# A change to a kernel

A Trainium2 kernel in raw Bass. Each change is traced through the code before it is run; then its result is given, and at the end why.

## The inputs

From the reference program:

~~~python
D_MODEL = 1024
BATCH = 1
SEQ = 256
DEPTH = 2
DEC_BATCH = 8
DEC_SEQ = 8
PAST_LEN = 1024
PAGE_SIZE = 128
N_A = DEPTH // 2
N_B = DEPTH - N_A
HEAD_DIM = 64
H_A = D_MODEL // HEAD_DIM
H_B = D_MODEL // HEAD_DIM
D_FF = ((8 * D_MODEL // 3 + 255) // 256) * 256
LORA_W = 64
LORA_A = 64
LORA_V = 32
LORA_G = 128
ATTN_BLOCK = 128
RMS_EPS = 1e-6
LNX_EPS = 64e-5
kernel_name = 'rwkv7_fox_yoco_macaron_step'
~~~

The reference program's inputs, by name, type and shape:

~~~text
x_prompt: float32 [1, 256, 1024]
x_sample: float32 [8, 8, 1024]
cache_k: float32 [80, 128, 16, 64]
cache_v: float32 [80, 128, 16, 64]
cache_logf: float32 [80, 128, 16]
state_wkv: float32 [1, 8, 16, 64, 64]
state_shift: float32 [1, 8, 1024]
page_table: int32 [8, 8]
ffn_norm: float32 [2, 2, 1024]
ffn_w_in: float32 [2, 2, 1024, 5632]
ffn_w_out: float32 [2, 2, 2816, 1024]
mix_norm: float32 [2, 1024]
rw_mu: float32 [1, 6, 1024]
rw_w_rkv: float32 [1, 3, 1024, 1024]
rw_w0: float32 [1, 1024]
rw_w1: float32 [1, 1024, 64]
rw_w2: float32 [1, 64, 1024]
rw_a0: float32 [1, 1024]
rw_a1: float32 [1, 1024, 64]
rw_a2: float32 [1, 64, 1024]
rw_v0: float32 [0, 1024]
rw_v1: float32 [0, 1024, 32]
rw_v2: float32 [0, 32, 1024]
rw_g1: float32 [1, 1024, 128]
rw_g2: float32 [1, 128, 1024]
rw_k_k: float32 [1, 1024]
rw_k_a: float32 [1, 1024]
rw_r_k: float32 [1, 16, 64]
rw_lnx_w: float32 [1, 1024]
rw_lnx_b: float32 [1, 1024]
rw_w_o: float32 [1, 1024, 1024]
kv_norm: float32 [1024]
w_kv: float32 [1024, 2048]
k_norm: float32 [64]
w_f: float32 [1024, 16]
b_f: float32 [16]
fox_w_q: float32 [1, 1024, 1024]
fox_q_norm: float32 [1, 64]
fox_w_o: float32 [1, 1024, 1024]
~~~

## The kernel

This version passes the check below. Parts that the changes do not touch are left out, as marked.

~~~python
from contextlib import ExitStack
import numpy as np
import concourse.bass as bass
from concourse import mybir
P = 128
D = 1024
DT = D // P
TP, BS, TS = 256, 8, 64
T = TP + TS
QS = TS // BS
H, HD = 16, 64
HP = H // 2
FF = 2816
# ... lines 14 to 16 left out
C = 64
CHUNKS = T // C
# ... lines 19 to 32 left out
def plan_tiles():
    first, owner = {}, []
    def add(name, n, who="d"):
        first[name] = len(owner)
        owner.extend(who * n if len(who) == 1 else who)
# ... lines 38 to 64 left out
        for lv in levels(n):
# ... lines 66 to 84 left out
    for x in "BKV":
        add(f"tok{x}0", 1, "a")
    add("g2", DT, "a")
    inverse(0)
    for c in range(CHUNKS):
# ... lines 90 to 93 left out
        add(f"U{c}", 2, "a")
        if n < CHUNKS:
            add(f"Gb{n}", 2)
            add(f"tokV{n}", 1, "a")
            add(f"S{c}", 2)
        add(f"Y{c}", 2)
        if n < CHUNKS:
            if n == CHUNKS - 1:
                for b in range(BS - 2, BS):
                    add(f"state_in{b}", 1, "a")
                add("wkv_prompt", 2)
# ... lines 105 to 118 stand in the diff
    add("norm_kv", 1, "a")
    add("kk", DT)
    add("logf", 1)
    add("k_norm", 1, "a")
# ... lines 123 to 175 left out
def const_arrays():
    i = np.arange(P)
    head, tok = i // C, i % C
    same = (head[:, None] == head[None, :])
# ... lines 180 to 191 left out
    for lv in range(1, 5):
# ... lines 193 to 220 left out
    at, out = {}, []
    n = 0
    for name, a in m.items():
        at[name] = (n, n + a.shape[1])
# ... lines 225 to 227 left out
def build(nc, A, O):
    first, owner = plan_tiles()
    def tl(name, m):
        return first[name] + m if name in first else first[f"{name}.{m // 2}"] + m % 2
    at, const_np = const_arrays()
    N_CONST = const_np.shape[1]
    freed = {"d": [0], "a": [0]}
# ... lines 235 to 247 left out
    with ExitStack() as ctx:
# ... lines 249 to 251 left out
        def S(name):
            if name not in sems:
                sems[name] = ctx.enter_context(nc.semaphore(name))
            return sems[name]
# ... lines 256 to 270 left out
        ps = ctx.enter_context(nc.psum_tensor("ps", [P, 8, 512], F32))
# ... lines 272 to 280 left out
        def K(name):
            return const[:, at[name][0]:at[name][1]]
# ... lines 283 to 321 left out
        act_freed = S("act_freed_bank")
# ... lines 323 to 350 left out
        def buf(j, n=1):
            if j < 5:
                x = xn_f[:, j * 512:(j + n) * 512]
            elif j < 21:
                x = ring[:, (j - 5) // 8, (j - 5) % 8 * 512:((j - 5) % 8 + n) * 512]
            else:
                x = extra[:, (j - 21) * 512:(j - 21 + n) * 512]
            return x.rearrange("p (m c) -> p m c", m=HP)
        X_, D_, W_ = (buf(j) for j in (0, 3, 4))
        Z_ = sb("Z", [P, 512])[:, :].rearrange("p (m c) -> p m c", m=HP)
        center_r = sb("center_r", [P, P], F32R)[:, :]
        def by_head(j, n):
            x = buf(j, n)
# ... lines 364 to 376 stand in the diff
        state_in = [slot_(2)[:, SLAB + j * D:SLAB + (j + 1) * D] for j in range(2)]
        halves_of = [slice(0, HD), slice(HD, P)]
        def S0_(b):
            return A_(6 + b % 2)[:, :, b // 2 * C:(b // 2 + 1) * C]
# ... lines 381 to 388 left out
        Bc, Kc, Vc = ([x[:, c] for c in range(CHUNKS)] for x in by_chunk)
# ... lines 390 to 465 left out
        def _(sp):
            free_at = [None] * SLOTS
            def load(slot, pieces, frees):
                if free_at[slot]:
                    sp.wait_ge(*free_at[slot])
                for dst, src in pieces:
                    sp.dma_start(dst, src).then_inc(S(f"slab{slot}"), 16)
# ... lines 473 to 489 left out
            def load_ffn(n, between=None, G=None):
# ... lines 491 to 502 left out
                with sp.Fori(1, 5) as i:
                    for j in range(4):
                        sp.wait_ge(tile_done, i * 8 + (base - 8 + 2 * j + 2))
                        src = w[:, bass.ds(i * 512 + (j // 2 * 256 + j % 2 * FF), 256)]
# ... lines 507 to 533 left out
            def other_consts():
# ... lines 535 to 537 left out
                sp.dma_start(b_f[0:H, :], A["b_f"].rearrange("(h a) -> h a", a=1)).then_inc(S("wf_in"), 16)
# ... lines 539 to 549 left out
            def store_states(p):
                sp.wait_ge(act_freed, freed["a"][first[f"SS{p}"] + 2])
# ... lines 552 to 633 left out
            for i in range(6):
                t, g, j = first["y"] + i, i % 3, i // 3
                sp.wait_ge(*((act_freed, freed["a"][t + 1]) if i % 2 else (dve_freed, freed["d"][t + 1])))
                dst = O["y_prompt"][0, g * P:(g + 1) * P] if g < 2 else O["y_sample"].rearrange("b t d -> (b t) d")
# ... lines 638 to 641 left out
        def _(pe):
            def begin(t):
                if t >= 8:
                    who = owner[t - 8]
                    pe.wait_ge({"d": dve_freed, "a": act_freed}[who], freed[who][t - 7])
            def end(mm):
                mm.then_inc(tile_done, 1)
# ... lines 649 to 657 left out
            def act_done(t):
                pe.wait_ge(act_freed, freed["a"][t + 1])
# ... lines 660 to 942 left out
            def tokens(name, src, c):
                t = first[f"tok{name}{c}"]
                begin(t)
                x = src.rearrange("p m c -> p (m c)")
                for j in range(4):
                    mm = pe.transpose(ps[:, t % 8, j * P:(j + 1) * P], x[:, j * P:(j + 1) * P], ident)
                end(mm)
            def centred(c):
                t = first[f"yc{c}"]
                begin(t)
                dve_done(first[f"Y{c}"] + 1)
                out = bank(t).rearrange("p (m c) -> p m c", m=HP)
                if c == CHUNKS - 1:
                    end(mmul(out, K("center"), chunk(Yf, c)))
                else:
                    mmul(out, center_r, chunk(AR_(3), c), True, False)
                    end(mmul(out, center_r, chunk(AR_(9), c), False, True))
            def bonus_totals(c):
                t = first[f"bo{c}"]
                begin(t)
                pe.wait_ge(S("rk_ready"), c + 1)
                end(mmul(bank(t).rearrange("p (m c) -> p m c", m=HP), pair, chunk(bonus, c)))
            def variance(c):
                t = first[f"var{c}"]
                begin(t)
                pe.wait_ge(S("y_sq"), c + 1)
                for m in range(DT):
                    g, c0 = m % 4 * 32, 6 - m // 4 * 2
                    mm = mmul(ps[g:g + 32, t % 8, 0:C], K("sums")[:, c0:c0 + 32], y_sq[c][:, m, :], m < 4, m >= 4)
                end(mm)
# ... lines 973 to 981 left out
            def own_state(hf):
# ... lines 983 to 986 left out
                for q in range(4):
                    p = 4 * hf + q
                    for g in range(2):
                        for j in range(2):
                            cc, to = p * T + TP + (4 * g + j) * QS, q * P + g * C + j * QS
# ... lines 992 to 999 left out
            def own_pairs(pr, cc):
                return own[pr, :, cc:cc + 3 * QS].rearrange("p s (x i) -> p s x i", i=QS)[:, :, 0::2, :]
            def inverse(c):
                lvs, two = levels(c), c % 2
                DT = DT_[two]
                def removed(p, b_, q):
                    for i, pr in enumerate(halves_of):
# ... lines 1007 to 1012 left out
                for lv in lvs:
                    if lv == 1:
                        pe.wait_ge(S("D_ready"), c + 1)
                    halves(f"Z{c}_{lv}", removed,
                           lambda hf: dve_done(first[f"DD{c}_{lv - 1}"] + hf if lv > 1 else first[f"Gb{c}"] + 1))
                    if c and lv == 1:
                        centred(c - 1)
# ... lines 1020 to 1026 stand in the diff
                        states_in(2 * c + lv - 6)
                    halves(f"DD{c}_{lv}", joined_turned if lv == 5 else joined,
                           lambda hf: act_done(first[f"Z{c}_{lv}"] + hf),
                           lambda hf: pe.wait_ge(S("DT_turned"), turn_count[c, lv - 1] + hf) if lv > 1 else None)
                    if c and lv == 1:
                        variance(c - 1)
                    if c and lv == 2:
# ... lines 1034 to 1066 stand in the diff
                if name == "V":
                    dve_done(tl("v", DT - 1))
                tokens(name, src[0], 0)
            act_done(first["g1"])
            for m in range(DT):
                t = first["g2"] + m
                begin(t)
                end(pe.matmul(bank(t, T), g2[:, m * P:(m + 1) * P], root[:, :], start=True, stop=True))
            inverse(0)
            for c in range(CHUNKS):
                n, two = c + 1, c % 2
                sample = n == CHUNKS
                def heads(b_, q, lhsT, rhs, p, start):
                    for e, pr in enumerate(halves_of):
                        mm = mmul(o(b_, q)(pr), lhsT(2 * p + e), rhs(2 * p + e), start, True)
                    return mm
                def solve_rhs(p, b_, q):
                    def across(pr):
                        return o(b_, q)(halves_of[1 - halves_of.index(pr)])
# ... lines 1086 to 1112 left out
                def outputs_of_chunk():
                    for hf in range(2):
# ... lines 1115 to 1120 left out
                        else:
                            act_done(first[f"U{c}"] + hf)
                        for q in range(4):
                            p = 4 * hf + q
                            for e, pr in enumerate(halves_of):
                                mm = pe.matmul(ps[pr, t % 8, q * C:(q + 1) * C], UV[two][:, 2 * p + e, :],
                                               G[two][:, 2 * p + e, C:2 * C], start=alone, stop=True,
                                               skip_group_check=True)
                        end(mm)
                if not sample:
                    grams("b", n)
                    if c:
                        outputs_of_state()
                    tokens("V", Vc[n], n)
                    halves(f"S{c}", lambda p, b_, q: heads(b_, q, lambda h_: BK_tok[two][:, h_, :],
                                                          lambda h_: UV[two][:, h_, :], p, True),
# ... lines 1137 to 1143 stand in the diff
                        states_in(BS - 2)
                        states_in(BS - 1)
                        halves("wkv_prompt", lambda p, b_, q: both(o(b_, q), at_(S_[n % 2], p), eye2),
# ... lines 1147 to 1162 stand in the diff
            ffn(1)
            gemm("kk", x_hi["kv"], x_lo["kv"], xn_ready("kv"), "kv")
            t = first["logf"]
            begin(t)
            pe.wait_ge(S("wf_split"), 1)
            for n, (w, x) in enumerate(((wf_hi, x_hi["kv"]), (wf_hi, x_lo["kv"]), (wf_lo, x_hi["kv"]))):
                for k in range(DT):
                    mm = pe.matmul(ps[0:H, t % 8, 0:T], w[:, k, :], x[:, k, :],
                                   start=(n == k == 0), stop=(n == 2 and k == DT - 1))
            end(mm)
# ... lines 1173 to 1175 left out
            def to_tokens(name, src, ready):
# ... lines 1177 to 1208 left out
            mmul(bank(t, TS), K("selcol")[0:H, :], FT_[:, TP:T]).then_inc(tile_done, first["nf_rep"] - t)
# ... lines 1210 to 1266 left out
            def fox_scores(hd):
# ... lines 1268 to 1278 left out
                pe.matmul(ps[:, FOX, 0:P], q_f[pr, m, 0:P], kT[pr, m, 0:P], start=False, stop=False,
                          skip_group_check=True)
                pe.matmul(ps[:, FOX, P:3 * P], q_f[pr, m, P:2 * P], kT[pr, m, 0:2 * P], start=False, stop=True,
                          skip_group_check=True).then_inc(S("fox_scores"), 1)
# ... lines 1283 to 1501 left out
        def _(act):
            def filled(t):
                act.wait_ge(tile_done, t + 1)
            def hi(s):
                slot, k, value = slabs[s]
                act.wait_ge(S(f"slab{slot}"), value)
                act.activation(part(s, 1), raw(s), ACT.Copy).then_inc(S("w_hi"), 1)
# ... lines 1509 to 1518 left out
            def next_input(name, src, m):
                act.wait_ge(dve_freed, freed["d"][first[src] + m + 1])
# ... lines 1521 to 1523 left out
            def root_mean(name):
                t = first["norm_" + name]
                filled(t)
                act.activation(root[:, :], bank(t, T), ACT.Sqrt, bias=eps, scale=1.0 / D).then_inc(act_freed, 1)
# ... lines 1528 to 1533 left out
            def ffn(n):
                base, s0 = first[f"up{n}"], first_slab[f"up{n}"]
                d0 = freed["d"][base]
                def ups(i):
                    for j in range(4):
                        slot, _, value = slabs[s0 + j + 2]
                        act.wait_ge(S(f"slab{slot}"), i * 16 + value)
                        act.activation(part(s0 + j + 2, 1), raw(s0 + j + 2), ACT.Copy).then_inc(S("w_hi"), 1)
                        if i is peeled and j == 0 and n != 2:
                            root_mean(f"ffn{n}")
                        for mt in range(2):
# ... lines 1545 to 1548 left out
                            else:
                                act.wait_ge(dve_freed, i * 8 + (d0 + 2 * j + mt + 1))
                                f = 2 * (j // 2) + mt
                                act.activation(hid_hi[:, bass.ds(i * 4 + f, 1), :], hid[:, bass.ds(i * 4 + f, 1), :],
                                               ACT.Copy).then_inc(S("hid_hi"), 1)
# ... lines 1554 to 1586 left out
            act.activation(part(0, 1)[:, 0:4], raw(0)[:, 0:4], ACT.Copy).then_inc(S("first_hi"), 1)
            first_high(2)
            act.wait_ge(S(f"slab{slabs[0][0]}"), 16)
            act.activation(part(0, 1)[:, 4:8], raw(0)[:, 4:8], ACT.Copy).then_inc(S("w_hi"), 1)
# ... lines 1591 to 1598 left out
            act.activation(rms_col, bank(t, 3), ACT.Sqrt, bias=eps, scale=1.0 / D).then_inc(act_freed, 1)
            hi(first_slab["k"] + 1)
            def high_inputs(name):
                for m in range(DT):
                    act.wait_ge(S("xs_raw"), mixes.index(name) * DT + m + 1)
                    act.activation(xs_hi[name][:, m, :], A_(mix_buf[name])[:, m, :], ACT.Copy).then_inc(S("xs_hi"), 1)
# ... lines 1605 to 1607 left out
            act.activation(root[HD:P, :], ps[HD:P, first["wa1"] % 8, 0:T], ACT.Copy).then_inc(act_freed, 1)
            hi(first_slab["k"] + 2)
            for m in range(DT):
                for e, (out, bias) in enumerate(((A_(6), "rw_w0"), (A_(7), "rw_a0"))):
                    t = first["wa2"] + 2 * m + e
                    filled(t)
                    act.activation(out[:, m, :], bank(t, T), ACT.Sigmoid, bias=prm(bias, m)).then_inc(act_freed, 1)
# ... lines 1615 to 1622 left out
            def r_out(q):
                for m in (2 * q, 2 * q + 1):
                    filled(tl("r", m))
                    act.activation(Rf[:, m, :], bank(tl("r", m), T), ACT.Copy).then_inc(act_freed, 1)
# ... lines 1627 to 1649 left out
            act.activation(root[:, :], bank(first["g1"], T), ACT.Sigmoid).then_inc(act_freed, 1)
            def copy_halves(name, dst):
                for hf in range(2):
                    filled(first[name] + hf)
                    act.activation(dst[:, 4 * hf:4 * hf + 4, :],
                                   bank(first[name] + hf, 256).rearrange("p (m c) -> p m c", m=4), ACT.Copy
                                   ).then_inc(act_freed, 1)
            def copy_tokens(name, to):
                t = first[name]
                filled(t)
                for i, rows_ in enumerate(halves_of):
                    x = ps[rows_, t % 8, :].rearrange("p (q e c) -> p q e c", q=4, e=2)
                    for e in range(2):
                        ins = act.activation(to(i, e), x[:, :, e, :], ACT.Copy)
                ins.then_inc(act_freed, 1)
            def own_half(dst):
                return lambda i, e: dst[halves_of[e], 2 * i + e:H:4, :]
            def other_half(dst):
                return lambda i, e: dst[halves_of[1 - e], 2 * i + e:H:4, :]
            def by_pair(dst):
                return lambda i, e: dst[halves_of[e], i:HP:2, :]
            def copy_removals(c):
                def bank_half(hf, e):
                    return ps[halves_of[1 - e], (first[f"U{c}"] + hf) % 8, 0:256].rearrange("p (m c) -> p m c", m=4)
                for hf in range(2):
                    filled(first[f"U{c}"] + hf)
                    for e in range(2):
                        ins = act.activation(UV[c % 2][halves_of[1 - e], 8 * hf + e:8 * hf + 8:2, :], bank_half(hf, e),
# ... lines 1678 to 1687 stand in the diff
            def copy_removed(c, lv):
                for hf in range(2):
                    t = first[f"Z{c}_{lv}"] + hf
                    filled(t)
# ... lines 1692 to 1694 left out
                    act.activation(z, x, ACT.Copy).then_inc(act_freed, 1)
            def copy_state(b):
                t = first[f"state_in{b}"]
                filled(t)
                act.activation(S0_(b), bank(t).rearrange("p (m i) -> p m i", m=HP), ACT.Copy).then_inc(act_freed, 1)
            def centred(c):
                t = first[f"yc{c}"]
                filled(t)
                yc = bank(t).rearrange("p (m c) -> p m c", m=HP)
                act.activation(y_sq[c], yc, ACT.Square).then_inc(S("y_sq"), 1)
                act.activation(chunk(Yf, c), yc, ACT.Copy).then_inc(act_freed, 1)
            def deviation(c):
                filled(first[f"var{c}"])
                act.activation(rn_, bank(first[f"var{c}"], C), ACT.Sqrt, bias=eps_ln, scale=1.0 / HD
                               ).then_inc(act_freed, 1)
            def affine(c, m0=0, m1=DT):
                act.wait_ge(S("y_scaled"), 4 * c + 4)
                for m in range(m0, m1):
                    act.activation(chunk(Yf, c)[:, m, :], chunk(Yf, c)[:, m, :], ACT.Identity,
                                   scale=prm("rw_lnx_w", m), bias=prm("rw_lnx_b", m)).then_inc(S("y_affine"), 1)
            def wo_high(c):
                act.wait_ge(S("wo_raw"), c + 1)
                act.activation(chunk(AR_(3), c), chunk(Yf, c), ACT.Copy).then_inc(S("wo_hi"), 1)
            def own_state(hf):
                for e, pr in enumerate(halves_of):
                    t = first[f"own_state{hf}"] + e
                    filled(t)
                    for x, rows_ in enumerate(halves_of):
                        src = ps[rows_, t % 8, :].rearrange("p (y s x c) -> p s y x c", s=2, x=2, c=2 * QS)
                        dst = own_TY[pr, :, 4 * hf:4 * hf + 4, :].rearrange("p s m (g x c) -> p s (m g) x c", g=2, x=2)
                        ins = act.activation(dst[:, :, :, x, :], src[:, :, :, x, :], ACT.Copy)
                    ins.then_inc(act_freed, 1)
            def inverse(c):
                for lv in levels(c):
                    copy_removed(c, lv)
                    if c and lv == 1:
# ... lines 1731 to 1737 stand in the diff
                        copy_tokens(f"tokK{c}", own_half(BK_tok[c % 2]))
                    elif c and lv > 3:
                        copy_state(2 * c + lv - 6)
                    if c and lv == 1:
                        deviation(c - 1)
                    if c and lv == 4:
                        affine(c - 1, 0, 4)
                    if c and lv == 5:
                        affine(c - 1, 4)
            unit_blocks(0)
            unit_blocks(1)
            copy_tokens("tokB0", other_half(BK_tok[0]))
            copy_tokens("tokK0", own_half(BK_tok[0]))
            copy_tokens("tokV0", own_half(UV[0]))
            for m in range(DT):
                filled(first["g2"] + m)
                act.activation(gf[:, m, :], bank(first["g2"] + m, T), ACT.Copy).then_inc(act_freed, 1)
            inverse(0)
            for c in range(CHUNKS):
                n = c + 1
                copy_halves(f"X{c}", X_)
# ... lines 1759 to 1766 stand in the diff
                        filled(first[f"Y{c}"] + hf)
                        act.activation(chunk(AR_(3), c)[:, 4 * hf:4 * hf + 4, :],
                                       bank(first[f"Y{c}"] + hf, 256).rearrange("p (m c) -> p m c", m=4), ACT.Copy
                                       ).then_inc(S("y_hi"), 1)
# ... lines 1771 to 1773 left out
                        copy_state(BS - 2)
                        copy_state(BS - 1)
                    inverse(n)
                if n == CHUNKS - 1:
# ... lines 1778 to 1783 stand in the diff
                for g in range(2):
                    t = first[f"SS{p}"] + g
# ... lines 1786 to 1798 stand in the diff
            act.wait_ge(S("wf_in"), 32)
            act.wait_ge(dve_freed, freed["d"][first["wo"] + DT])
            act.activation(wf_hi, w_f, ACT.Copy).then_inc(S("wf_hi"), 1)
            ffn(1)
            def head_roots(name, src_name, src, dst, sq_sem, norm_name, ahead=4, out=None, before_root=None):
                for q in range(4):
# ... lines 1805 to 1808 left out
                    for m in (2 * q, 2 * q + 1):
                        act.wait_ge(dve_freed, freed["d"][first[src_name] + m + 1])
                        act.activation(dst[:, m, :], src[:, m, :], ACT.Square).then_inc(S(sq_sem), 1)
# ... lines 1812 to 1814 left out
                to = sg[:, 0, :] if out is None else out
                act.activation(to, bank(first[name], to.shape[1]), ACT.Sqrt, bias=eps,
                               scale=1.0 / HD).then_inc(act_freed, 1)
# ... lines 1818 to 1824 left out
            for g, n in ((0, P), (1, P), (2, TS)):
                for j in range(2):
                    t = first["v_tok"] + 2 * g + j
                    filled(t)
                    act.activation(v_tok[0:n, g, j * 512:(j + 1) * 512], bank(t, 512, n), ACT.Copy).then_inc(act_freed, 1)
            act.wait_ge(S("k_stored"), 48)
            ffn(2)
            def own_columns(name, dst):
                filled(first[name])
                act.activation(dst[:, :, TP:T], bank(first[name]).rearrange("p (x t) -> p x t", x=DT), ACT.Copy
                               ).then_inc(act_freed, 1)
            def query_square(m, cs):
                act.activation(q_sq[:, m, cs], q_f[:, m, cs], ACT.Square).then_inc(S("q_sq"), 1)
            def query_root(name, c0, n):
                filled(first[name])
                act.activation(root[:, c0:c0 + n], bank(first[name], n), ACT.Sqrt, bias=eps, scale=1.0 / HD
                               ).then_inc(act_freed, 1)
# ... lines 1842 to 1860 left out
            def probability_copy(b):
# ... lines 1862 to 1869 left out
                act.activation(p_T[0:TS, 8, :], ps[0:TS, SCORES[b % 2][1], 0:P], ACT.Copy).then_inc(S("pT_ready"), 1)
            def fox_columns(hd):
                act.wait_ge(S("fox_turned"), hd + 1)
                act.activation(pT[:, hd % 2, :], ps[:, FOX, 0:3 * P], ACT.Copy).then_inc(S("fox_pT"), 1)
# ... lines 1874 to 1880 left out
            def fox_out(m):
                act.wait_ge(S("fox_values"), m + 1)
                act.activation(oT[:, m, 0:TP], ps[:, FOX, 0:TP], ACT.Copy).then_inc(S("fox_out"), 1)
                act.activation(oT_hi[:, m, 0:TP], ps[:, FOX, 0:TP], ACT.Copy).then_inc(S("o_hi"), 1)
# ... lines 1885 to 1973 left out
            act.activation(part(s, 1)[:, 0:4], raw(s)[:, 0:4], ACT.Copy).then_inc(S("half_hi"), 1)
            act.activation(part(s, 1)[:, 4:8], raw(s)[:, 4:8], ACT.Copy).then_inc(S("w_hi"), 1)
            output_columns(7)
            act.wait_ge(S("o_out"), 2 * BS)
            act.activation(oT_hi[:, :, TP:T], oT[:, :, TP:T], ACT.Copy).then_inc(S("o_hi"), 1)
            gemm("fo", "ffn3")
            ffn(3)
            for i in (1, 3, 5):
# ... lines 1982 to 1984 left out
                act.activation(y_tok[0:n, g, j * 512:(j + 1) * 512], bank(t, 512, n), ACT.Copy).then_inc(act_freed, 1)
        @block.vector
        def _(dve):
            steps = [0]
            def link(ins):
                steps[0] += 1
                ins.then_inc(S("dve_step"), 1)
# ... lines 1992 to 1994 left out
            def free(ins, n=1):
                ins.then_inc(dve_freed, n)
            TT, TS_, STT, CP = dve.tensor_tensor, dve.tensor_scalar, dve.scalar_tensor_tensor, dve.tensor_copy
# ... lines 1998 to 2002 left out
            def inverse_root(name):
                t = first["norm_" + name]
                dve.wait_ge(act_freed, freed["a"][t + 1])
# ... lines 2006 to 2010 left out
            def add_square(name, m):
                i = norms.index(name)
                dve.wait_ge(S("sq_ready"), i * DT + m + 1)
                if m == 0:
                    ins = CP(root[:, :], sg[:, 0, :])
                else:
                    dve.wait_ge(S("sq_added"), i * DT + m)
                    ins = TT(root[:, :], root[:, :], sg[:, m % 2, :], ALU.add)
                ins.then_inc(S("sq_added"), 1)
# ... lines 2020 to 2026 left out
            def mixer_norm(param):
                dve.wait_ge(act_freed, freed["a"][first["norm_mix0"] + 1])
# ... lines 2029 to 2035 left out
                for m in range(DT):
                    ins = STT(xn[:, m, :], h[:, m, :], prm(param, m, 0), bank(t, T), ALU.mult, ALU.mult)
                    ins.then_inc(S("xn_raw"), 1)
# ... lines 2039 to 2156 left out
            def head_rn(name, root_, rn):
                dve.wait_ge(act_freed, freed["a"][first[name] + 1])
# ... lines 2159 to 2177 left out
            def sums_to(m0, m1):
                for m in range(m0, m1):
                    ins = dve.tensor_tensor_scan(cum[:, m, :], K("chunk"), sig[:, m, :], 0.0, ALU.mult, ALU.add)
# ... lines 2181 to 2192 left out
            CP(shc[:, :, 1:BS + 1], xs_sample[:, :, :, QS - 1]).then_inc(S("shift_cols"), 1)
# ... lines 2194 to 2239 left out
            def scan_inputs(cs):
# ... lines 2241 to 2250 left out
                def bonuses():
                    link(TT(v["bo"], v["R"], v["K"], ALU.mult))
                    TT(v["bo"], v["bo"], r_k.unsqueeze(2).to_broadcast([P, DT, C]), ALU.mult).then_inc(S("rk_ready"), 1)
# ... lines 2254 to 2264 left out
            dve.wait_ge(act_freed, freed["a"][tl("r", DT - 1) + 1])
# ... lines 2266 to 2283 left out
            def masked(c, mask):
                dve.wait_ge(S("DT_unit"), c + 1)
                for j in range(4):
                    hf, e = j // 2, j % 2
                    t, pr = first[f"G{'ab'[hf]}{c}"] + e, halves_of[1 - e]
                    filled(t)
                    ins = dve.copy_predicated(DT_[c % 2][pr, 4 * hf:4 * hf + 4, 1:C:2], over(K("first")[pr, :]).bitcast(I32),
                                              four(t, P)[pr, :, 1:C:2])
                    if j == 3:
                        ins.then_inc(S("DT_ready"), 1)
                    free(TT(G[c % 2][:, 8 * hf + e:8 * hf + 8:2, :], four(t, P), over(K(mask)), ALU.mult))
# ... lines 2295 to 2307 left out
            def inverse_deviation(c):
                dve.wait_ge(act_freed, freed["a"][first[f"var{c}"] + 1])
                dve.reciprocal(rn_, rn_).then_inc(S("y_rn"), 1)
            def scaled(c):
                t = first[f"rep{c}"]
                wrap = min(4, 8 - t % 8)
                for g0, g1 in ((0, wrap), (wrap, 4)):
                    if g0 < g1:
                        filled(t + g1 - 1)
                        b0 = (t + g0) % 8
# ... lines 2318 to 2322 left out
            def gated(c):
                y = chunk(Yf, c)
                dve.wait_ge(S("y_affine"), DT * c + DT)
                dve.wait_ge(dve_freed, freed["d"][first[f"bo{c}"] + 1])
                link(TT(y, y, chunk(bonus, c), ALU.add))
                TT(y, y, chunk(gf, c), ALU.mult).then_inc(S("wo_raw"), 1)
# ... lines 2329 to 2337 left out
            def inverse(c):
# ... lines 2339 to 2366 left out
                if c == 1:
                    dve.wait_ge(act_freed, freed["a"][first["g2"] + DT])
# ... lines 2369 to 2373 left out
            TT(bonus[:, :, 0:C], W_, r_k.unsqueeze(2).to_broadcast([P, DT, C]), ALU.mult).then_inc(S("rk_ready"), 1)
            diagonal(0)
            inverse(0)
            for c in range(CHUNKS):
# ... lines 2378 to 2380 left out
                if not sample:
                    masked(n, "gram_" + kind)
                    diagonal(n)
                    for hf in range(2):
# ... lines 2385 to 2388 left out
                        if c == 0:
                            free(TT(S_[n % 2][:, hs, :], four(t), wc, ALU.mult))
                        else:
                            link(TT(S_[n % 2][:, hs, :], four(t), S_[two][:, hs, :], ALU.add))
                            free(TT(S_[n % 2][:, hs, :], S_[n % 2][:, hs, :], wc, ALU.mult))
                if sample:
                    for hf in range(2):
                        t = first[f"Y{c}"] + hf
                        filled(t)
                        hs = slice(4 * hf, 4 * hf + 4)
                        dve.wait_ge(act_freed, freed["a"][first[f"own_state{hf}"] + 2])
                        free(TT(chunk(Yf, c)[:, hs, :], four(t), own_Y[:, hs, :], ALU.add))
                    lo(first_slab["wo"])
                else:
                    for hf in range(2):
                        hs = slice(4 * hf, 4 * hf + 4)
                        dve.wait_ge(S("y_hi"), 2 * c + hf + 1)
                        free(TT(chunk(AR_(9), c)[:, hs, :], four(first[f"Y{c}"] + hf),
                                chunk(AR_(3), c)[:, hs, :].bitcast(F32), ALU.subtract))
                    if n == CHUNKS - 1:
# ... lines 2409 to 2424 stand in the diff
            lo(first_slab["wo"] + 1)
            def residual(name, norm_name):
                for q in range(4):
                    lo(first_slab[name] + q + 2)
# ... lines 2429 to 2496 left out
            TS_(upto, K("later"), -1.0, 1.0, ALU.mult, ALU.add).then_inc(S("upto_ready"), 1)
# ... lines 2498 to 2512 left out
            def new_masks():
                dve.memset(mask_new.rearrange("p b k -> p (b k)"), NEG).then_inc(S("mask_step"), 1)
                dve.wait_ge(S("mask_step"), 1)
                for b in range(BS):
                    ins = CP(mask_new[:, b, b * QS:(b + 1) * QS], K("new"))
# ... lines 2518 to 2543 left out
            def query_reciprocal(name, c0, n):
                dve.wait_ge(act_freed, freed["a"][first[name] + 1])
                dve.reciprocal(rs[:, c0:c0 + n], root[:, c0:c0 + n]).then_inc(S("q_rn"), 1)
            def sample_scaled():
# ... lines 2548 to 2550 left out
                for half in range(2):
                    x = q_f[:, 4 * half:4 * half + 4, TP:T]
                    ins = STT(x, x, hn_scale[:, 1:2], ps[:, t % 8:t % 8 + 4, half * TS:half * TS + TS], ALU.mult, ALU.mult)
# ... lines 2554 to 2581 left out
            TT(q_cur[0].rearrange("p (x g q) -> p x g q", x=DT, g=4),
               bank(first["q_own"]).rearrange("p (x t) -> p x t", x=DT)[:, :, 0:QS].unsqueeze(2).to_broadcast([P, DT, 4, QS]),
               group.unsqueeze(1).unsqueeze(3).to_broadcast([P, DT, 4, QS]), ALU.mult).then_inc(S("q_cur"), 1)
# ... lines 2585 to 2588 left out
            def fox_scored(hd):
                s, st = s_pr[hd % 2], fstat[:, hd % 2, :]
                dve.wait_ge(S("fox_scores"), hd + 1)
                TT(s[:, :], ps[:, FOX, 0:3 * P], K("causal"), ALU.add).then_inc(S("fox_scored"), 1)
# ... lines 2593 to 2741 left out
        def _(pool):
            pool.wait_ge(S("param_in"), 16)
            pool.wait_ge(S(f"slab{LORA}"), low_rank[1])
            for j, row in enumerate(("w", "a")):
                r = row_of["rw_mu"] + mix_row[row] * DT
                pool.tensor_tensor(wa1_mu[:, :, j * HD:(j + 1) * HD], wa1[:, :, j * HD:(j + 1) * HD],
                                   par[:, 0, r:r + DT].unsqueeze(2).to_broadcast([P, DT, HD]), ALU.mult
# ... lines 2749 to 2753 left out
            def state_in_(b):
                if b >= 2:
                    pool.wait_ge(tile_done, first[f"state_in{b - 2}"] + 1)
                pool.dma_start(state_in[b % 2][0:HD, :].rearrange("p (g j) -> p g j", g=H),
# ... lines 2758 to 2762 left out
                state_in_(2 * c)
                state_in_(2 * c + 1)
            pool.wait_ge(dve_freed, freed["d"][first["wkv_prompt"] + 2])
            for e in range(2):
# ... lines 2767 to 2781 stand in the diff
                    pool.wait_ge(*((dve_freed, freed["d"][t]) if name == "k" else (act_freed, freed["a"][t])))
                    if g < 2:
                        dst = O[name + "_prompt"][0, g * P:(g + 1) * P].rearrange("t h d -> t (h d)")
                    else:
                        dst = O[name + "_sample"].rearrange("b t h d -> (b t) (h d)")
                    pool.dma_start(dst, src[0:P if g < 2 else TS, g, :]).then_inc(S(name + "_stored"), 16)
# ... lines 2788 to 2823 left out
            pool.wait_ge(act_freed, freed["a"][first["q_own"] + 1])
# ... lines 2825 to 2862 left out
def kernel(**inputs):
# ... lines 2864 to 2874 left out
    for name, shape in _OUTS:
        O[name] = nc.dram_tensor("out_" + name, shape, F32, kind="ExternalOutput").ap()
# ... lines 2877 to 2879 left out
~~~

## The check

Each version is built for the chip and then run in the instruction-level simulator with its race detector on. The run must end, and the outputs must be finite and agree with the reference within bounds. A version can fail by a data race, a semaphore race, a deadlock, NaN or inf, wrong values, a read of memory that it has not written, or a refusal by the build. The simulator fills memory that was never written with NaN and refuses most reads of bytes that still belong to an earlier tile. The race detector takes semaphore waits and drains, with what follows from them, as order. Queue order serves between TensorE's matmuls and transposes, except in the row-tile case below; on another engine it does not order a compute instruction's write after an earlier compute instruction's read, whatever the distance. It also counts as data races, when nothing orders them, two engines on one PSUM bank and 32-partition quadrant, reads included; two matmuls from different row tiles of one tiling mode into one bank and quadrant; and two Pool instructions in which different Q7 cores both read or both write the same 16 partitions, the cores being counted from each operand's start partition. A wait on an engine's compute instruction covers its earlier compute instructions. Most reads of SBUF or PSUM bytes last written under another tensor's name are refused, padding included.

## Change 1, to the kernel above

~~~diff
--- before.py
+++ after.py
@@ -105,14 +105,13 @@
                 add(f"bo{c}", 1)
             inverse(n)
     c = CHUNKS - 1
+    add(f"bo{c}", 1)
+    add(f"yc{c}", 1, "a")
     for p in range(HP):
         add(f"SS{p}", 2, "a")
         if p == 0:
-            add(f"yc{c}", 1, "a")
-            add(f"bo{c}", 1)
+            add(f"var{c}", 1, "a")
         if p == 1:
-            add(f"var{c}", 1, "a")
-        if p == 2:
             add(f"rep{c}", 4)
     add("wo", DT)
     ffn(1)
@@ -364,13 +363,14 @@
             return x.rearrange("p m c -> p (m c)").rearrange("p (h c) -> p h c", h=H)
         G = [by_head(5, 4), by_head(9, 4)]
         UV, BK_tok = [by_head(13, 2), by_head(1, 2)], [by_head(15, 2), by_head(17, 2)]
-        K_sample, B_sample, U_sample = buf(15), buf(16), buf(1)
+        keys_sample = [buf(15), buf(16)]
+        values_sample = [buf(1), buf(2)]
         DT_, S_ = [buf(21), buf(22)], [buf(23), buf(24)]
         own_TY = G[1].rearrange("p h c -> p (h c)")[:, 0:1024].rearrange("p (s m c) -> p s m c", s=2, m=HP)
         own_T, own_Y = own_TY[:, 0, :, :], own_TY[:, 1, :, :]
         BK = [G[1].rearrange("p h c -> p (h c)")[:, (j + 2) * 512:(j + 3) * 512].rearrange(
             "p (e b i) -> p e b i", e=2, b=4) for j in range(2)]
-        B_last, K_last = DT_[1], S_[1]
+        keys_last = [DT_[1], S_[1]]
         state_out = [x.rearrange("p m c -> p (m c)") for x in (X_, Z_, D_)]
         y_sq = [W_ if c == CHUNKS - 1 else X_ for c in range(CHUNKS)]
         rn_ = rs[:, 0:C]
@@ -1020,7 +1020,7 @@
                     if c == CHUNKS - 1:
                         own_state(lv - 1)
                         pe.wait_ge(S("last_ready"), lv)
-                        tokens("BK"[lv - 1], (B_last, K_last)[lv - 1], c)
+                        tokens("BK"[lv - 1], keys_last[lv - 1], c)
                     elif c and lv in (2, 3):
                         tokens("BK"[lv - 2], (Bc, Kc)[lv - 2][c], c)
                     elif c and lv > 3:
@@ -1034,33 +1034,27 @@
                         spread(c - 1)
                     if c and lv == 5:
                         bonus_totals(c - 1)
-            def sample_tokens(p, x, src):
-                t = first[f"SS{p}"]
-                uv = BK[p % 2][:, 1 - x]
-                for g in range(2):
-                    for e in range(2):
-                        r = slice(64 * e + 32 * g, 64 * e + 32 * g + 32)
-                        mm = pe.matmul(ps[e * HD:(e + 1) * HD, (t + g) % 8, 0:256], src(r, e),
-                                       uv[r].rearrange("p b j -> p (b j)"), start=(x == 0), stop=(x == 1),
-                                       skip_group_check=True)
-                    if x:
-                        end(mm)
-            def sample_values(p):
+            def sample_states(p):
                 t = first[f"SS{p}"]
                 begin(t)
                 begin(t + 1)
-                pe.wait_ge(S("K_masked"), p + 1)
-                sample_tokens(p, 0, lambda r, e: UV[0][r, 2 * p + e, :])
                 pe.wait_ge(S("S0_scaled"), p // 4 * 2 + 2)
                 for b in range(BS):
                     for pr in halves_of:
                         pe.matmul(ps[pr, (t + b // 4) % 8, b % 4 * C:(b % 4 + 1) * C], S0_(b)[pr, p, :], eye2(pr),
-                                  start=False, stop=False, skip_group_check=True)
-            def sample_removals(p):
-                pe.wait_ge(S("B_masked"), p + 1)
-                if p % 4 == 0:
-                    act_done(first[f"U{CHUNKS - 1}"] + p // 4)
-                sample_tokens(p, 1, lambda r, e: U_sample[r, p, :])
+                                  start=(b % 4 == 0), stop=False, skip_group_check=True)
+            def sample_updates(p):
+                t = first[f"SS{p}"]
+                pe.wait_ge(S("keys_masked"), 2 * p + 2)
+                if p == 0:
+                    pe.wait_ge(S("values_placed"), 4)
+                    act_done(first[f"U{CHUNKS - 1}"] + 1)
+                for g in range(2):
+                    for pr in halves_of:
+                        mm = pe.matmul(ps[pr, (t + g) % 8, 0:256], values_sample[g][pr, p, :],
+                                       BK[p % 2][pr, g].rearrange("p b j -> p (b j)"), start=False, stop=True,
+                                       skip_group_check=True)
+                    end(mm)
             grams("a", 0)
             grams("b", 0)
             for name, src in (("B", Bc), ("K", Kc), ("V", Vc)):
@@ -1137,7 +1131,7 @@
                            lambda hf: act_done(first[f"tokK{c}"]),
                            lambda hf: act_done(first[f"U{c}"] + hf))
                 else:
-                    sample_values(0)
+                    sample_states(0)
                 outputs_of_chunk()
                 if not sample:
                     if n == CHUNKS - 1:
@@ -1147,16 +1141,15 @@
                                lambda hf: dve_done(first[f"S{c}"] + hf))
                         bonus_totals(c)
                     inverse(n)
+            bonus_totals(CHUNKS - 1)
+            centred(CHUNKS - 1)
             for p in range(HP):
                 if p:
-                    sample_values(p)
-                sample_removals(p)
+                    sample_states(p)
+                sample_updates(p)
                 if p == 0:
-                    centred(CHUNKS - 1)
-                    bonus_totals(CHUNKS - 1)
+                    variance(CHUNKS - 1)
                 if p == 1:
-                    variance(CHUNKS - 1)
-                if p == 2:
                     spread(CHUNKS - 1)
             pe.wait_ge(S("wo_split"), CHUNKS)
             gemm("wo", AR_(3), AR_(9))
@@ -1678,10 +1671,15 @@
                                              ACT.Copy)
                     ins.then_inc(S("removals") if c == CHUNKS - 1 else act_freed, 1)
                 if c == CHUNKS - 1:
-                    for hf in range(2):
-                        for e in range(2):
-                            ins = act.activation(U_sample[halves_of[e], 4 * hf:4 * hf + 4, :], bank_half(hf, e), ACT.Copy)
-                        ins.then_inc(act_freed, 1)
+                    b0 = first[f"U{c}"] % 8
+                    assert b0 < 7
+                    for e in range(2):
+                        for g in range(2):
+                            to, fr = HD * e + 32 * (1 - g), HD * (1 - e) + 32 * g
+                            ins = act.activation(
+                                values_sample[g][to:to + 32, :, :].rearrange("p (f m) c -> p f m c", f=2),
+                                ps[fr:fr + 32, b0:b0 + 2, 0:256].rearrange("p f (m c) -> p f m c", m=4), ACT.Copy)
+                    ins.then_inc(act_freed, 2)
             def unit_blocks(c):
                 act.activation(DT_[c % 2], K("eye2").unsqueeze(1).to_broadcast([P, HP, C]), ACT.Copy
                                ).then_inc(S("DT_unit"), 1)
@@ -1731,7 +1729,7 @@
                         centred(c - 1)
                     if c == CHUNKS - 1:
                         own_state(lv - 1)
-                        copy_tokens(f"tok{'BK'[lv - 1]}{c}", by_pair((B_sample, K_sample)[lv - 1]))
+                        copy_tokens(f"tok{'BK'[lv - 1]}{c}", by_pair(keys_sample[lv - 1]))
                     elif c and lv == 2:
                         copy_tokens(f"tokB{c}", other_half(BK_tok[c % 2]))
                     elif c and lv == 3:
@@ -1759,8 +1757,6 @@
                 copy_removals(c)
                 if c + 2 < CHUNKS:
                     unit_blocks(c + 2)
-                if c == CHUNKS - 1:
-                    affine(c - 1)
                 if n < CHUNKS:
                     copy_tokens(f"tokV{n}", own_half(UV[n % 2]))
                     for hf in range(2):
@@ -1778,6 +1774,7 @@
                     filled(first[f"state_in{BS - 1}"])
                     hi(first_slab["wo"])
             act.wait_ge(S("wkv_prompt_out"), 32)
+            centred(CHUNKS - 1)
             for p in range(HP):
                 if p >= 3:
                     act.wait_ge(S(f"state_out{p % 3}"), 16 * (p // 3))
@@ -1786,13 +1783,15 @@
                     filled(t)
                     act.activation(state_out[p % 3][:, g * 256:(g + 1) * 256], bank(t, 256), ACT.Copy).then_inc(act_freed, 1)
                 if p == 0:
-                    centred(CHUNKS - 1)
+                    deviation(CHUNKS - 1)
+                    affine(CHUNKS - 2, 0, 4)
+                if p == 1:
+                    affine(CHUNKS - 2, 4)
+                if p == 2:
+                    affine(CHUNKS - 1)
+                if p == 3:
                     wo_high(CHUNKS - 2)
-                if p == 1:
-                    deviation(CHUNKS - 1)
-                if p == 3:
-                    affine(CHUNKS - 1)
-                if p == 5:
+                if p == 4:
                     wo_high(CHUNKS - 1)
             hi(first_slab["wo"] + 1)
             gemm("wo", "ffn1")
@@ -2409,16 +2408,19 @@
                         copied("wkv_prompt", W_)
                         filled(first[f"Y{c}"] + 1)
                         wl = Ef[:, :, TP + QS - 1:T:QS].unsqueeze(3).to_broadcast([P, HP, BS, QS])
-                        for dst, src in ((B_last, Bc[n]), (K_last, Kc[n])):
-                            TT(dst.rearrange("p m (b q) -> p m b q", b=BS),
-                               src.rearrange("p m (b q) -> p m b q", b=BS), wl, ALU.mult
-                               ).then_inc(S("last_ready"), 1)
+                        for g, dst in enumerate(keys_last):
+                            for x, src in enumerate((Kc[n], Bc[n])):
+                                at_h = 32 * (g ^ x)
+                                ins = TT(dst[:, :, at_h:at_h + 32].rearrange("p m (b q) -> p m b q", q=QS),
+                                         src[:, :, 32 * g:32 * g + 32].rearrange("p m (b q) -> p m b q", q=QS),
+                                         wl[:, :, 4 * g:4 * g + 4, :], ALU.mult)
+                            ins.then_inc(S("last_ready"), 1)
                         bonus_out(c)
                     inverse(n)
             bonus_out(CHUNKS - 1)
-            gated(CHUNKS - 2)
             inverse_deviation(CHUNKS - 1)
             scaled(CHUNKS - 1)
+            gated(CHUNKS - 2)
             wo_low(CHUNKS - 2)
             gated(CHUNKS - 1)
             wo_low(CHUNKS - 1)
@@ -2767,15 +2769,20 @@
                 pool.dma_start(O["wkv_prompt"][0, 0].rearrange("(m e) i j -> e i m j", e=2)[e],
                                W_[e * HD:(e + 1) * HD, :, :]).then_inc(S("wkv_prompt_out"), 16)
             pool.wait_ge(tile_done, first[f"Y{CHUNKS - 2}"] + 2)
-            def masked(name, j, src, p):
-                pool.tensor_tensor(BK[p % 2][:, j, :, :], src[:, p, :].unsqueeze(1).to_broadcast([P, 4, C]),
-                                   K("quarter").unsqueeze(2).to_broadcast([P, 4, C]), ALU.mult).then_inc(S(name), 1)
+            pool.wait_ge(act_freed, freed["a"][first[f"tokV{CHUNKS - 1}"] + 1])
+            for e in range(2):
+                for g in range(2):
+                    r = slice(HD * e + 32 * g, HD * e + 32 * g + 32)
+                    pool.tensor_copy(values_sample[g][r, :, :], UV[0][r, e:H:2, :]).then_inc(S("values_placed"), 1)
+            def masked(g, p):
+                pool.tensor_tensor(BK[p % 2][:, g, :, :], keys_sample[g][:, p, :].unsqueeze(1).to_broadcast([P, 4, C]),
+                                   K("quarter").unsqueeze(2).to_broadcast([P, 4, C]), ALU.mult).then_inc(S("keys_masked"), 1)
             pool.wait_ge(act_freed, freed["a"][first[f"tokK{CHUNKS - 1}"] + 1])
             for p in range(HP):
                 if p >= 2:
                     pool.wait_ge(tile_done, first[f"SS{p - 2}"] + 2)
-                masked("K_masked", 1, K_sample, p)
-                masked("B_masked", 0, B_sample, p)
+                masked(0, p)
+                masked(1, p)
             for name, src in (("v", v_tok), ("k", k_tok)):
                 for g in range(3):
                     t = first[name + "_tok"] + 2 * g + 2
~~~

### Trace

1. Hunks in order.
- Plan: bo4, yc4 move before SS0; var4 follows SS0, rep4 follows SS1.
- Buffers: keys_sample = buf(15), buf(16); values_sample = buf(1), buf(2); keys_last = DT_[1], S_[1].
- PE inverse: tokens read keys_last.
- PE: sample_states (start at b%4==0) and sample_updates (64-row matmuls; waits keys_masked, values_placed, U4).
- PE: sample_states(0) at c=4; tail reordered.
- Act copy_removals: four 32-partition copies from two banks, act_freed += 2, assert b0 < 7.
- Act inverse: by_pair(keys_sample).
- Act: affine(3) leaves the loop; tail reordered.
- DVE: four half-writes into keys_last; gated(3) moves after scaled(4).
- Pool: four copies UV[0] to values_sample; masked(g, p) on keys_masked.

2. Tile order. CHUNKS = 320/64 = 5. With u = first["U4"] and U4, Y4 added in turn at c=4: U4 u, u+1; Y4 u+2, u+3; bo4 u+4; yc4 u+5; SS0 u+6, u+7; var4 u+8; SS1 u+9, u+10; rep4 u+11 to u+14; SS2 onwards. Lines 90 to 93, before U4, are left out. PE's ends run Y4, bonus_totals, centred, sample_updates(0), variance, sample_updates(1), spread, which matches. Act frees yc4, SS0, var4, SS1 in plan order; DVE frees Y4, bo4, rep4 likewise. The assert depends on u % 8, which the change does not move. sample_values(0) in the old code had SS0 = u+4, whose begin waited on u-4 and u-3, so nothing printed fixes u % 8; that sum cannot be formed.

3. Does sample_states(0) block PE? It runs before outputs_of_chunk and does `begin(t)`, `begin(t + 1)` with t = u+6, so it waits for tiles u-2 and u-1 to be freed. These precede U4 and PE has already ended them. X4 is two tiles, freed by act's `copy_halves(f"X{c}", X_)` once filled. No tile at or after u is required, so no cycle forms here. SS0's banks (u+6, u+7) differ from the banks of u to u+5.

4. Open accumulation groups. Bank of SS: start=True at b=0 for each pr clears bits on two quadrants of that bank; b=1..3 overwrite on clear bits, columns 64 to 255. b=4 starts the second bank. The Trainium skill, PSUM — Partial Sum Buffer, states that first_mm on only the first matmul per bank and quadrant works with disjoint columns. The update then adds onto set bits over 0:256. Y4, bo4, yc4 fall between but use other banks. The two row tiles (pr 0:64 and 64:128) write different quadrants, in both functions, so the row-tile rule is not met.

5. Tail deadlock. Act after centred(4): SS0 copy, deviation(4), affine(3, 0, 4) waits y_scaled ≥ 16, produced by scaled(3) in DVE's inverse(4), before the tail. At p=2, affine(4) waits y_scaled ≥ 20: scaled(4) needs rep4, which needs spread after SS1 and y_rn after var4; all come earlier on act. begin(rep4) waits tiles u+3 to u+6, freed by then. gated(3) waits y_affine ≥ 32, met at p=1. wo_high(3) at p=3 waits wo_raw ≥ 4, from gated(3); wo_high(4) waits gated(4), y_affine ≥ 40 from p=2. PE's SS tiles up to p=4 need only earlier frees. wo_high(3) writes chunk(AR_(3), 3), read by PE centred(3), long ended under filled waits. The chain is acyclic.

6. Values. For g=0: x=0 puts K tokens 0:32 at columns 0:32, x=1 puts B tokens 0:32 at 32:64. For g=1: K tokens 32:64 at 32:64, B tokens 32:64 at 0:32. After transposition, keys_sample[g] holds in rows 64e+32g the K tokens of group g and in rows 64e+32(1-g) the B tokens. Pool places V at rows r = 64e+32g of values_sample[g]; act places U at `to` = 64e+32(1-g), from PSUM rows 64(1-e)+32g, as `bank_half` did with halves_of[1-e]. Tokens pair up; "quarter" served both 32-row groups before, so it repeats every 32 rows. last_ready still counts 1 then 2, each on the later write. Every row of both buffers is written. The arithmetic agrees with the old form.

7. values_sample aliases UV[1] = by_head(1, 2), bufs 1 and 2. Pool writes after `tile_done ≥ first["Y3"] + 2`, covering PE's S3 and Y3 reads of UV[1]. Act's writes follow filled(U4+1), later still. Pool and act write disjoint partitions. Act's copies read both U4 banks after both filled waits; only act reads them. PE reads after values_placed ≥ 4 and act_done(U4+1); the +2 lands in one increment from the last copy.

8. Pool's read of UV[0]. `UV[0][r, e:H:2, :]` for half e reads heads of parity e on partitions of half e: own_half positions, written by tokV4 and awaited through act_freed. copy_removals(4) writes `UV[0][halves_of[1 - e], ... e::2]`, the other half, so the bytes are disjoint.

9. Pool against Pool, the four new copies. No wait stands between them. Both operands span 32 partitions from starts 0, 32, 64, 96. The check counts cores from each operand's start partition, so each copy uses cores 0 and 1: copy (0,0) has core 0 on 0:16, core 1 on 16:32; copy (0,1) core 0 on 32:48, and so on. Among the four, the partition ranges are disjoint, so no 16 partitions are shared.

10. Pool copies against masked. masked(0,0) spans 128 partitions: core 2 reads and writes partitions 32:48. Copy (0,1) read and wrote partitions 32:48 with core 0. The check counts as a race two Pool instructions in which different cores both read or both write the same 16 partitions. What orders copy (1,1) before masked(0,0)? Between them stands only `pool.wait_ge(act_freed, ... tokK4 + 1)`. tokK4 is freed by act in inverse(4), through PE's tokens on last_ready. PE waits on values_placed only in sample_updates(0), which itself needs keys_masked ≥ 2 first. No printed act, PE or DVE wait ahead of tokK4 follows values_placed. The Trainium skill, GPSIMD Engine Reference, states that consecutive Pool instructions are no barrier between the cores. Copies (0,1), (1,0), (1,1) and masked(0,0) therefore meet on partitions 32:128 with different cores and no semaphore between them. The tensors differ (UV[0] and buf 1, 2 against buf 15 and BK), but the rule as worded names partitions, not bytes. This is a race by that wording on every schedule.

11. keys_masked. Masked ops increment by 1 in Pool order, waits at 2, 4, ... 16; p ≥ 2 waits on SS(p-2) ends before rewriting BK[p % 2]. BK against PE reads of G[1] is held by the unchanged Y3 wait. This closes.

12. Weighing. Deadlock, PSUM flags, values and cross-engine ordering close. The assert rests on an unchanged, unprinted tile index. The one finding is step 10: partial-partition Pool copies followed by a full-partition Pool instruction with no ordering wait. It stands unless the detector also requires the same bytes. The forecast is a data race on the Pool engine.

Verdict before the run: it fails with a data race (chance of passing: 42 in 100).

### Result

The version failed with a data race.

~~~text
RaceCondition: Serialization hazard (Pool instruction with Q7 core 0 reading SBUF partitions 32-47 then Pool instruction with Q7 core 2 reading SBUF partitions 32-47): the earlier instruction is Pool instruction #21 and engine Pool is only synchronized with Pool instructions through #7 when the current instruction issues; two Q7 cores both reading, or both writing, the same 16 SBUF partitions at the same time can corrupt data and hang the Pool engine (seen on trn2 hardware). Make the Pool engine wait for the earlier instruction's completion before it issues the current one.
Earlier instruction:
I-17085 :  PL TensorCopy out=[dt.float32@xn_set+82944:[[2560, 32], [1, 512]]] in=[dt.float32@ring_set+397312:[[12288, 32], [128, 8], [1, 64]]]  update:S[values_placed]++1
Current instruction:
I-17089 :  PL TensorTensor wait:S[act_freed_bank]>=131 out=[dt.float32@ring_set+3072:[[12288, 128], [1, 256]]] in=[dt.float32@ring_set+5120:[[12288, 128], [0, 4], [1, 64]], dt.float32@const_set+2184:[[2773, 128], [1, 4], [0, 64]]] op=AluOpType.mult  update:S[keys_masked]++1
~~~

## Trying a fix

Step 10 found it. Pool #21, TensorCopy, is copy (0,1) into values_sample[1]: Q7 core 0 reads partitions 32-47. I-17089 is masked(0, 0), where core 2 reads them; its act_freed_bank wait for 131 does not cover that copy. Pool must wait for all four values_placed increments.

~~~diff
--- before.py
+++ after.py
@@ -2778,4 +2778,5 @@
                 pool.tensor_tensor(BK[p % 2][:, g, :, :], keys_sample[g][:, p, :].unsqueeze(1).to_broadcast([P, 4, C]),
                                    K("quarter").unsqueeze(2).to_broadcast([P, 4, C]), ALU.mult).then_inc(S("keys_masked"), 1)
+            pool.wait_ge(S("values_placed"), 4)
             pool.wait_ge(act_freed, freed["a"][first[f"tokK{CHUNKS - 1}"] + 1])
             for p in range(HP):
~~~

Four copies each raise values_placed by 1, so a wait for 4 completes all of them before masked(0, 0) issues. Their increments depend on nothing after the wait, so it adds no deadlock. The copies among themselves touch disjoint partitions, and every masked instruction spans all 128 with the same core assignment. What remains is a fault later in the run that this one hid, such as in the reordered tail; the trace found none there. Chance of passing: 85 in 100.

The patched version passed the check.

The run confirms that waiting for `values_placed` to reach 4 ends the reported race and that the full check finds no other fault; the patched version was not run on a chip. The patch cures the fault. It gives up the overlap between the four copies and `masked(0, 0)`, and no other part of the change. The two Pool waits could stand in either order.

## Why change 1 failed

The deciding rule is in the check: two Pool instructions in which different Q7 cores both read or both write the same 16 partitions need an order between them, whatever the bytes.

Before change 1, the printed code put no partial-partition Pool copy ahead of `masked`, and each `masked` instruction spans 128 partitions, one core per group.

The message reports that the overlap can corrupt data and hang the Pool engine, as seen on trn2.

The trace in hindsight. Step 10 decided it, and the pair it names is the pair reported. One phrase there is false of the reads: "The tensors differ". Both reads lie in `ring` (`ring_set+397312`, `ring_set+5120`); only the bytes differ.

The result settles step 12's doubt: the detector does not require the same bytes. It also shows that `assert b0 < 7` of step 2 held. Step 3 (X4's place), step 5 (`scaled(3)`, `spread`) and step 6 ("quarter") rested on left-out lines; the patched version keeps that code unchanged and passed, so no second fault was hidden behind the first.

To carry over. When a change adds a Pool instruction whose operands start at a partition other than 0, count cores from each operand's start and compare reads with reads and writes with writes, against the Pool instructions before it and after it, even on unrelated bytes. Where different cores both read or both write the same 16 partitions, look for a Pool drain between them, or a Pool wait that follows the completion of the earlier instruction or of a later Pool compute instruction.
